# A change to a kernel

A Trainium2 kernel in Tile. Each change is traced through the code before it is run; then its result is given, and at the end why.

## The inputs

From the reference program:

~~~python
D_MODEL = 2048
BATCH = 1
SEQ = 512
DEPTH = 1
DEC_BATCH = 8
DEC_SEQ = 16
PAST_LEN = 512
CHUNK = 64
Q_BLOCK = 128
A_HEADS = 8
A_DK = 64
A_DV = 2 * A_DK
A_WIDTH = A_HEADS * A_DV
B_HEAD = 64
B_WIDTH = D_MODEL - A_WIDTH
B_HEADS = B_WIDTH // B_HEAD
W_RANK = 64
A_RANK = 64
G_RANK = 128
RW_COLS = 3 * B_WIDTH + W_RANK + A_RANK + G_RANK
RW_SPLITS = [B_WIDTH, 2 * B_WIDTH, 3 * B_WIDTH, 3 * B_WIDTH + W_RANK, 3 * B_WIDTH + W_RANK + A_RANK]
IN_COLS = 3 * A_WIDTH + RW_COLS
D_FF = 5632
FFN_CONV = 3
EPS = 1e-6
GN_EPS = 64e-5
kernel_name = 'hymba_diffattn_rwkv7_convffn_stream'
_first_inputs = setup_inputs
_narrow_inputs = setup_inputs
~~~

The reference program's inputs, by name, type and shape:

~~~text
x_prompt: float32 [1, 512, 2048]
x_sample: float32 [8, 16, 2048]
c_prompt: float32 [1, 2048]
c_sample: float32 [8, 2048]
cache_k: float32 [1, 8, 512, 8, 128]
cache_v: float32 [1, 8, 512, 8, 128]
state_wkv: float32 [1, 8, 16, 64, 64]
state_shift: float32 [1, 8, 3328]
state_ffn_conv: float32 [1, 8, 2, 11264]
w_ada: float32 [1, 2048, 12288]
b_ada: float32 [1, 12288]
g_pre_mix: float32 [1, 2048]
g_post_mix: float32 [1, 2048]
g_pre_ffn: float32 [1, 2048]
g_post_ffn: float32 [1, 2048]
w_in: float32 [1, 2048, 6400]
lam_q1: float32 [1, 64]
lam_k1: float32 [1, 64]
lam_q2: float32 [1, 64]
lam_k2: float32 [1, 64]
g_subln: float32 [1, 128]
mu_shift: float32 [1, 3328]
w0: float32 [1, 1024]
w_w2: float32 [1, 64, 1024]
a0: float32 [1, 1024]
w_a2: float32 [1, 64, 1024]
w_g2: float32 [1, 128, 1024]
k_k: float32 [1, 1024]
k_a: float32 [1, 1024]
r_k: float32 [1, 16, 64]
ln_x_w: float32 [1, 1024]
ln_x_b: float32 [1, 1024]
w_out: float32 [1, 2048, 2048]
w_up: float32 [1, 2048, 11264]
w_conv_ffn: float32 [1, 3, 11264]
w_down: float32 [1, 5632, 2048]
~~~

## The kernel

This version passes the check below. Parts that the changes do not touch are left out, as marked.

~~~python
import math
from contextlib import ExitStack
import concourse.bass as bass
import concourse.tile as tile
from concourse import mybir
from concourse._compat import with_exitstack
F32 = mybir.dt.float32
F16 = mybir.dt.float16
I32 = mybir.dt.int32
AF = mybir.ActivationFunctionType
ALU = mybir.AluOpType
AX = mybir.AxisListType
P = 128
D = 2048
KD = 16
TP = 512
NS = 8
TS = 16
T = TP + NS * TS
HN = ((0, 384), (384, 640))
HF = ((320, 640), (0, 320))
DFF = 5632
NPAIR = DFF // P
SECS = (6, 6, 6, 2, 6, 6, 6, 6)
HT = T // 2
NPE = 6
WS = 3
WF = 4
WH = 5
RING = 5
NE = 2
EPS = 1e-6
GN_EPS = 64e-5
SW = 64.0
SH = 16.0
INV = 1.0 / (SW * SH)
LAM_INIT = 0.8 - 0.6 * math.exp(-0.3 * 0)
C_DEC = math.exp(-0.5)
V_BADA = 0
V_GPM = 96
V_GPO = 112
V_GPF = 128
V_GPOF = 144
V_MU = 160
V_W0 = 186
V_A0 = 194
V_KK = 202
V_KA = 210
V_RK = 218
V_LNW = 226
V_LNB = 234
V_GSUB = 242
NV = V_GSUB + 1
C_BONE = 0
C_CEN = 128
C_MP = 256
C_MS = 320
C_SM = 384
C_DP = 386
C_DS = 450
C_SEL = 530
C_NEG = 539
C_LM = 795
C_E16 = 797
NC = 813
C_ID = NC
# ... lines 67 to 96 left out
class Interleave:
    SLACK = 0.4
    class Task:
        def __init__(self, gen, prio, t):
            self.gen, self.prio, self.t, self.want, self.held, self.send = gen, prio, t, None, [], None
    def __init__(self):
        self.on = False
        self.clk = 0.0
        self.eng = {"A": 0.0, "V": 0.0}
        self.cur = None
        self.tasks = []
        self.mk = None
        self.busy_pump = False
    def start(self, banks):
        self.on = True
        self.free_at = {b: 0.0 for b in banks}
        self.pinned = set()
    def off(self):
        self.on = False
    def pe(self, cost):
        self.clk += cost
        if self.cur:
            self.cur.t = self.clk + 0.2
    def op(self, e, cost):
        s = max(self.eng[e], self.cur.t if self.cur else self.clk)
        self.eng[e] = s + cost
        if self.cur:
            self.cur.t = self.eng[e] + 0.12
    def wait(self, us):
        if self.cur:
            self.cur.t = max(self.cur.t, self.clk) + us
    def spawn(self, gen, prio, t=None):
        if t is None:
            t = self.cur.t if self.cur else self.clk
        self.tasks.append(self.Task(gen, prio, t))
        self.tasks.sort(key=lambda z: z.prio)
    def take(self):
        b = min((b for b in self.free_at if b not in self.pinned), key=lambda b: self.free_at[b])
        self.pinned.add(b)
        return b
    def unpin(self, b):
        self.pinned.discard(b)
        self.free_at[b] = self.cur.t if self.cur else self.clk
    def ready(self, z, now):
        w = z.want
        if callable(w):
            return w()
        if z.t + self.SLACK > now:
            return False
        n = w[1] if isinstance(w, tuple) else (w or 0)
        return n <= sum(1 for b, t in self.free_at.items() if b not in self.pinned and t + self.SLACK <= now)
    def resume(self, z):
# ... lines 149 to 159 left out
        prev, self.cur = self.cur, z
# ... lines 161 to 167 left out
        z.held = []
        self.cur = prev
    def pump(self):
        if not self.on or self.cur:
            return
        go = True
        while go:
            go = False
            for z in list(self.tasks):
                if self.ready(z, self.clk):
                    self.resume(z)
                    go = True
                    break
    def step(self):
        assert self.tasks
        self.pump()
        self.clk += 0.1
    def drain(self, cond):
        while not cond():
            self.step()
@with_exitstack
def layer_kernel(ctx: ExitStack, tc: tile.TileContext, xT, cT, vecs, consts, lamv, wada1, wada2,
                 winT, lora, sshT, wkv0, ckT, cvN, woutT, wupT, wdnT, chist, cwT,
                 yT, kTo, vTo, wkvp, wkvs, shTo, cvo):
    nc = tc.nc
    uid = [0, 0]
    def nm(s):
        uid[0] += 1
        return f"{s}_{uid[0]}"
    S = Interleave()
    MUL, ADD, SUB = ALU.mult, ALU.add, ALU.subtract
    def free(o):
        n = 1
        for d in o.shape[1:]:
            n *= d
        return n
    def mm(out, lhsT, rhs, start, stop):
        nc.tensor.matmul(out, lhsT, rhs, start=start, stop=stop, skip_group_check=True)
        n = free(out)
        if rhs.dtype == F16:
            S.pe(n / 2400 + 0.002)
        else:
            m = out.shape[0]
            S.pe(max(64, n) * 4 / 2400 / (4 if m <= 32 else 2 if m <= 64 else 1) + 0.005)
    def act(out, in_, func, scale=1.0, bias=0.0, accum=None):
        if accum is None:
            nc.scalar.activation(out, in_, func, scale=scale, bias=bias)
        else:
            nc.scalar.activation(out, in_, func, scale=scale, bias=bias, accum_out=accum)
        S.op("A", free(out) * 0.833e-3 + 0.22)
    def tt(out, a, b, op):
        nc.vector.tensor_tensor(out, a, b, op)
        S.op("V", free(out) * 1.04e-3 + 0.07)
    def ts(out, a, s1, s2=None, op0=ALU.mult, op1=None):
        if op1 is None:
            nc.vector.tensor_scalar(out, a, s1, None, op0)
        else:
            nc.vector.tensor_scalar(out, a, s1, s2, op0, op1)
        S.op("V", free(out) * 0.55e-3 + 0.07)
    def stt(out, a, s, b, op0, op1):
        nc.vector.scalar_tensor_tensor(out, a, s, b, op0, op1)
        S.op("V", free(out) * 1.04e-3 + 0.07)
    def cpy(out, a, psum=False):
        nc.vector.tensor_copy(out, a)
        S.op("V", free(out) * (1.04e-3 if psum else 0.55e-3) + 0.07)
    def rec(out, a):
        nc.vector.reciprocal(out, a)
        S.op("V", free(out) * 6.5e-3 + 0.07)
    def rmax(out, a):
        nc.vector.reduce_max(out, a, axis=AX.X)
        S.op("V", free(a) * 1.04e-3 + 0.07)
    cp = ctx.enter_context(tc.tile_pool(name="cp", bufs=1))
    dr = ctx.enter_context(tc.tile_pool(name="dr", bufs=1, space=bass.MemoryType.DRAM))
    pp = ctx.enter_context(tc.tile_pool(name="pp", bufs=1, space=bass.MemoryType.PSUM))
    wp = ctx.enter_context(tc.tile_pool(name="wp", bufs=1))
    ap_ = ctx.enter_context(tc.tile_pool(name="ap", bufs=1))
    def bank(i):
        return pp.tile([P, 512], F32, tag=f"b{i}", name=nm("ps"))
    S.mk = bank
    class Rot:
        def __init__(self, ids):
            self.ids, self.i = ids, 0
        def __call__(self):
            b = bank(self.ids[self.i % len(self.ids)])
            self.i += 1
            return b
    ident = cp.tile([P, P], F32, name="ident")
    ones = cp.tile([P, P], F32, name="ones")
    ggm = cp.tile([P, KD, 9], F32, name="ggm")
    gsf = cp.tile([P, KD, 9], F32, name="gsf")
    shf = cp.tile([P, KD, 9], F32, name="shf")
    ggf = cp.tile([P, KD, 9], F32, name="ggf")
    mxd = [dr.tile([P, 2, T], F16, name=f"mxd{i}") for i in range(KD)]
    x1d = dr.tile([P, KD, T], F32, name="x1d")
    def split(hl, st, n):
        act(hl[:, 0, :n], st[:, :n], AF.Copy, scale=SW)
        stt(hl[:, 1, :n], st[:, :n], SW, hl[:, 0, :n], MUL, SUB)
    wpools = [(wp, WS)]
    def unit(src, n):
        st = wp.tile([P, 1024], F32, tag="ws", bufs=WS, name=nm("ws"))
        nc.sync.dma_start(st[:, :n], src)
        hl = wp.tile([P, 2, 1024], F16, tag="wh", bufs=WH, name=nm("wh"))
        split(hl, st, n)
        return hl
    def gstep(ps, it, rhs, n0, n1, first, last):
        hl, kk, k = it
        n = n1 - n0
        wh_, wl_ = hl[:, 0, kk * P:(kk + 1) * P], hl[:, 1, kk * P:(kk + 1) * P]
        rh, rl = rhs(k, 0, n0, n1), rhs(k, 1, n0, n1)
        mm(ps[:, :n], wh_, rh, first, False)
        mm(ps[:, :n], wh_, rl, False, False)
        mm(ps[:, :n], wl_, rh, False, last)
    def gemm(ps, order, rhs, n0, n1):
        for i, it in enumerate(order):
            gstep(ps, it, rhs, n0, n1, i == 0, i == len(order) - 1)
            S.pump()
    def rsqrt(out, src, pool, tag):
        shp = list(src.shape)
        y = pool.tile(shp, F32, tag=tag + "y", name=nm("rsy"))
        t = pool.tile(shp, F32, tag=tag + "t", name=nm("rst"))
        hx = pool.tile(shp, F32, tag=tag + "h", name=nm("rsh"))
        ts(t.bitcast(I32), src.bitcast(I32), 1, None, ALU.arith_shift_right)
        ts(y.bitcast(I32), t.bitcast(I32), -1, 0x5F3759DF, MUL, ADD)
        ts(hx, src, -0.5)
        for it in range(3):
            tt(t, y, y, MUL)
            tt(t, t, hx, MUL)
            stt(out if it == 2 else y, t, 1.5, y, ADD, MUL)
    def split_act(hl, src, n0, n1):
        act(hl[:, 0, n0:n1], src, AF.Copy)
        tt(hl[:, 1, n0:n1], src, hl[:, 0, n0:n1], SUB)
    def sv(ap2):
        return ap2.rearrange("p (s t) -> p s t", t=TS)
    def sb(v):
        return v.unsqueeze(2).broadcast_to([P, NS, TS])
    hT = ap_.tile([P, KD, 2, T], F16, tag="A", name="hT")
    def rh_h(k, part, n0, n1):
        return hT[:, k, part, n0:n1]
    START = (49, 48, 24, 32, 40)
    mix_pool = ctx.enter_context(ExitStack())
    mc = mix_pool.enter_context(tc.tile_pool(name="mc", bufs=1))
    cst = mc.tile([P, NC], F32, name="cst")
    vec = mc.tile([P, NV], F32, name="vec")
    cta = mc.tile([P, KD, 32], F32, name="cta")
    ssh = mc.tile([P, 26, NS], F32, name="ssh")
    sho = mc.tile([P, 26, 9], F32, name="sho")
    w0h = mc.tile([P, 8], F32, name="w0h")
    a0h = mc.tile([P, 8], F32, name="a0h")
    nkk_v = mc.tile([P, 8], F32, name="nkk_v")
    ka2 = mc.tile([P, 8], F32, name="ka2")
    kb2 = mc.tile([P, 8], F32, name="kb2")
    gsub = mc.tile([P, 1], F32, name="gsub")
    lam = mc.tile([P, 1], F32, name="lam")
    dpl = mc.tile([P, 64], F32, name="dpl")
    dsl = mc.tile([P, 80], F32, name="dsl")
    lpa = mix_pool.enter_context(tc.tile_pool(name="lpa", bufs=1))
    def ext_tile():
        return lpa.tile([P, 1 + TP + NS * (TS + 1)], F32, tag="ext", bufs=3, name=nm("ext"))
    def ext_s(e):
        return e[:, 1 + TP:].rearrange("p (s t) -> p s t", t=TS + 1)
    def ext_mix(pool, e, idx, tag):
        es = ext_s(e)
        x = pool.tile([P, T], F32, tag=tag, name=nm(tag))
# ... lines 331 to 342 left out
    with ExitStack() as sx:
        sp = sx.enter_context(tc.tile_pool(name="sp", bufs=1))
        cin = sp.tile([P, KD, 9], F32, name="cin")
        gsm = sp.tile([P, KD, 9], F32, name="gsm")
        shm = sp.tile([P, KD, 9], F32, name="shm")
        lam_in = sp.tile([P, 4, 64], F32, name="lam_in")
        xs = [sp.tile([P, T], F32, name=f"x_{j}") for j in range(KD)]
# ... lines 350 to 359 left out
        cth = sp.tile([P, KD, 9], F32, name="cth")
        act(cth, cin, AF.Tanh, scale=0.5)
        ts(cth, cth, 0.5, 0.5, MUL, ADD)
        tt(cta[:, :, 0:9], cth, cin, MUL)
        acc = sp.tile([P, T], F32, name="sqs")
        for j in range(KD):
            sq = acc if j == 0 else sp.tile([P, T], F32, tag="sq", bufs=3, name=nm("sq"))
# ... lines 367 to 372 left out
        ms = sp.tile([P, 5], F32, name="ms")
        rs = sp.tile([P, 5], F32, name="rs")
        ts(ms, stb[:, 0:5], 1.0 / D, EPS, MUL, ADD)
        rsqrt(rs, ms, sp, "rq")
        rb = sp.tile([P, T], F32, name="rb")
        for n0, n1 in HN:
# ... lines 379 to 382 left out
        b1 = sp.tile([P, KD], F32, name="b1")
        g16 = sp.tile([P, KD], F32, name="g16")
# ... lines 385 to 393 left out
        for j in range(KD):
# ... lines 395 to 398 left out
            for a in range(4):
                w = sp.tile([P, 1024], F32, tag="wa", bufs=8, name=nm("wa"))
# ... lines 401 to 404 left out
            asb = sp.tile([P, 256], F32, tag="asb", bufs=2, name=nm("asb"))
# ... lines 406 to 411 left out
            xn = sp.tile([P, T], F32, tag="xn", bufs=2, name=nm("xn"))
            tt(xn, xs[j], rb, MUL)
            hf = sp.tile([P, T], F32, tag="hf", bufs=2, name=nm("hf"))
            act(hf[:, 0:TP], xn[:, 0:TP], AF.Identity, scale=gsm[:, j, 0:1], bias=shm[:, j, 0:1])
            tt(sv(hf[:, TP:T]), sv(xn[:, TP:T]), sb(gsm[:, j, 1:9]), MUL)
            tt(sv(hf[:, TP:T]), sv(hf[:, TP:T]), sb(shm[:, j, 1:9]), ADD)
            split_act(hT[:, j], hf, 0, T)
            for n, ci in enumerate(START):
                hl, kk = units0[ci], j % 8
                wh_, wl_ = hl[:, 0, kk * P:(kk + 1) * P], hl[:, 1, kk * P:(kk + 1) * P]
                for r in range(2):
                    o = pbank[ci][:, 0:TP] if r == 0 else sbank[ci]
                    n0, n1 = (0, TP) if r == 0 else (TP, T)
                    first = j == 0 and (r == 0 or n == 0)
                    mm(o, wh_, rh_h(j, 0, n0, n1), first, False)
                    mm(o, wh_, rh_h(j, 1, n0, n1), False, False)
                    mm(o, wl_, rh_h(j, 0, n0, n1), False, j == KD - 1)
        ts(w0h, vec[:, V_W0:V_W0 + 8], 0.5)
        ts(a0h, vec[:, V_A0:V_A0 + 8], 0.5)
# ... lines 431 to 434 left out
        lpr = sp.tile([P, 2, 64], F32, name="lpr")
        lsm = sp.tile([P, 2], F32, name="lsm")
        tt(lpr, lam_in[:, 0:4:2, :], lam_in[:, 1:4:2, :], MUL)
        nc.vector.reduce_sum(lsm, lpr, axis=AX.X)
        act(lsm, lsm, AF.Exp)
        stt(lam, lsm[:, 0:1], LAM_INIT, lsm[:, 1:2], ADD, SUB)
        lco = sp.tile([P, 2], F32, name="lco")
        lam1 = sp.tile([P, 1], F32, name="lam1")
        ts(lam1, lam, -1.0, -1.0, MUL, ADD)
        for j in range(2):
            stt(lco[:, j:j + 1], cst[:, C_LM + j:C_LM + j + 1], lam1, ones[:, 0:1], MUL, ADD)
        ts(dpl, cst[:, C_DP:C_DP + 64], lco[:, 0:1])
        ts(dsl, cst[:, C_DS:C_DS + 80], lco[:, 1:2])
        for ci in START:
            e = ext_tile()
            act(e[:, 1:1 + TP], pbank[ci][:, 0:TP], AF.Copy, scale=INV)
            act(ext_s(e)[:, :, 1:TS + 1], sv(sbank[ci]), AF.Copy, scale=INV)
            first_ext[ci] = e
            if ci == 49:
                sg = ext_mix(lpa, e, ci - 24, "SG")
                act(sg, sg, AF.Tanh, scale=0.5)
                ts(sg, sg, 0.5, 0.5, MUL, ADD)
            elif ci == 48:
                tw = ext_mix(lpa, e, ci - 24, "TW")
                act(tw[0:64, :], tw[0:64, :], AF.Tanh)
    lp = mix_pool.enter_context(tc.tile_pool(name="lp", bufs=1, reuse_waits="tile"))
    man = ctx.enter_context(ExitStack())
    man.enter_context(tc.manual_schedule(engines={mybir.EngineType.PE}))
    S.start([2, 3, 4, 5, 6, 7])
    gb = Rot([0, 1])
    fl = set()
    def in_chunk(ci, evac):
        us = [unit(winT[ci, :, u * 1024:(u + 1) * 1024], 1024) for u in range(2)]
        order = [(us[k // 8], k % 8, k) for k in range(KD)]
        for h, (n0, n1) in enumerate(HN):
            ps = gb()
            gemm(ps, order, rh_h, n0, n1)
            evac(h, n0, n1, ps)
    def rw_in(ci):
        e = ext_tile()
        def ev(h, n0, n1, ps):
            if h == 0:
                act(e[:, 1:385], ps[:, 0:384], AF.Copy, scale=INV)
            else:
                act(e[:, 385:513], ps[:, 0:128], AF.Copy, scale=INV)
                act(ext_s(e)[:, :, 1:TS + 1], sv(ps[:, 128:256]), AF.Copy, scale=INV)
        in_chunk(ci, ev)
        return e
    HS = (slice(0, 64), slice(64, 128))
    HB = (slice(0, 32), slice(64, 96))
    HK = (slice(32, 64), slice(96, 128))
    HB16 = (slice(0, 16), slice(64, 80))
    NB = 10
    wrow = lp.tile([P, 20], F32, name="wrow")
    nc.vector.memset(wrow, 1.0)
    zer = lp.tile([P, T], F32, tag="pts", name="zer")
    nc.vector.memset(zer, 0.0)
    tds = [dr.tile([2 * NB, 32, 2, 32], F32, name=f"td{i}") for i in range(2)]
    for z in tds:
        nc.gpsimd.dma_start(z.rearrange("b (q t) u j -> (b q) (t u j)", q=4), zer[0:8 * NB, 0:512])
    v16 = lambda z: z.rearrange("p (b t) -> p b t", t=16)
    v32 = lambda z: z.rearrange("p (b t) -> p b t", t=32)
    segs = {}
    def on_halves(pst, fn):
        for (n0, n1), ps in zip(HN, pst):
            fn(ps[:, :n1 - n0], n0, n1)
    class Seg:
        def __init__(self):
            self.AR = lp.tile([P, NB, 64], F32, tag="AR", bufs=2, name=nm("AR"))
            self.GB = lp.tile([P, NB, 128], F32, tag="GB", bufs=2, name=nm("GB"))
            self.VT = lp.tile([P, NB, 64], F32, tag="VT", bufs=2, name=nm("VT"))
    def rwkv(c, er, ek, ev):
# ... lines 507 to 512 left out
        xv = ext_mix(lp, ev, 16 + c, "xv")
        fl.add(("ext", c))
        if c > 1:
            yield lambda: ("out", c - 2) in fl
        wl = lp.tile([P, 256], F32, tag="lora", bufs=2, name=nm("lora"))
        nc.sync.dma_start(wl, lora[c])
        L0 = lp.tile([P, T], F32, tag="L0", name=nm("L0"))
        L1 = lp.tile([P, T], F32, tag="L1", name=nm("L1"))
        th = lp.tile([P, T], F32, tag="th", name=nm("th"))
        nk = lp.tile([P, T], F32, tag="nk", name=nm("nk"))
        t2 = lp.tile([P, T], F32, tag="t2", name=nm("t2"))
        dcol = lp.tile([P, 24], F32, tag="dcol", bufs=2, name=nm("dcol"))
        bo = lp.tile([P, T], F32, tag="bo", bufs=2, name=nm("bo"))
        S.wait(3.0)
        pst = yield 2
        on_halves(pst, lambda ps, n0, n1: mm(ps, wl[0:64, 0:P], tw[0:64, n0:n1], True, True))
# ... lines 529 to 534 left out
        cur, nxt = L1, L0
# ... lines 536 to 543 left out
        act(Dc, L1, AF.Exp, scale=-0.5 * C_DEC)
        act(Rc, L1, AF.Exp, scale=0.5 * C_DEC)
# ... lines 546 to 548 left out
        sq = lp.tile([P, T], F32, tag="t2", name=nm("sq"))
# ... lines 550 to 557 left out
        act(t2, th, AF.Identity, scale=ka2[:, c:c + 1], bias=kb2[:, c:c + 1])
# ... lines 559 to 564 left out
        def bonus():
            pst = yield 2
            on_halves(pst, lambda ps, n0, n1: mm(ps, cst[:, C_BONE:C_BONE + P], t2[:, n0:n1], True, True))
            on_halves(pst, lambda ps, n0, n1: tt(bo[:, n0:n1], xv[:, n0:n1], ps, MUL))
            fl.add(("bonus", c))
        S.spawn(bonus(), 1)
        S.spawn(chain(c, wl, dcol, bo), 0)
        for s in range(2):
# ... lines 573 to 575 left out
            AR, GB, VT = sg_.AR, sg_.GB, sg_.VT
            BT = lp.tile([P, NB, 64], F32, tag="BT", name=nm("BT"))
# ... lines 578 to 599 left out
            gd = dr.tile([2 * NB, 32, 32], F32, tag="gd", bufs=2, name=nm("gd"))
# ... lines 601 to 632 left out
    def inverse(c, s, gd):
        GB, VT = segs[c, s].GB, segs[c, s].VT
        td = tds[s]
        S.wait(4.0)
        yield 0
        AU = lp.tile([4 * NB, 16, 16], F32, tag="AU", bufs=2, name=nm("AU"))
        TU = lp.tile([4 * NB, 2, 16, 16], F32, tag="TU", bufs=2, name=nm("TU"))
# ... lines 640 to 642 left out
        X = TU[:, 0]
        tuf = TU.rearrange("p u t j -> p (u t j)")
        nc.gpsimd.memset(tuf, 0.0)
        nc.gpsimd.memset(tuf[:, 0:256:17], 1.0)
        S.wait(4.0)
        yield 0
        for k in range(15):
            n, m = 15 - k, k + 1
            tm = lp.tile([4 * NB, 64], F32, tag="fs", bufs=2, name=nm("fs"))
# ... lines 652 to 656 left out
        for d in range(2):
            o = slice(16 * d, 16 * d + 16)
            for u in range(2):
                nc.sync.dma_start(td[:, o, u, o], TU[2 * NB * d:2 * NB * d + 2 * NB, u])
        S.wait(4.0)
        yield 0
        for h in range(2):
            nc.sync.dma_start(VT[HB[h]], td[NB * h:NB * h + NB].rearrange("b t u j -> t b (u j)"))
        S.wait(4.0)
        yield 0
        ps, = yield 1
        UT = lp.tile([P, NB, 16], F32, tag="UT", name=nm("UT"))
# ... lines 669 to 674 left out
        ps, = yield 1
# ... lines 676 to 690 left out
    def first(sg_, i, pc, rhs_s, w):
        N = 64 * w
        def vrep(h):
            v = sg_.VT[HK[h], i, :]
            return v if w == 1 else v.unsqueeze(1).broadcast_to([32, w, 64])
        for h in range(2):
            mm(pc[HB[h], 0:N], sg_.AR[HS[h], i, 0:32], rhs_s(h), True, False)
        for h in range(2):
            mm(pc[HK[h], 0:N], ident[HK[h], HK[h]], vrep(h), True, True)
        for h in range(2):
            mm(pc[HB[h], 0:N], sg_.GB[HK[h], i, 0:32], vrep(h), False, True)
    def streams(c, ys, dcol):
        sn = lp.tile([P, NS, 64], F32, tag="sn", name=nm("sn"))
# ... lines 704 to 706 left out
        GB, AR = sg_.GB, sg_.AR
        for q in range(4):
# ... lines 709 to 711 left out
            XV = lp.tile([P, 128], F32, tag="XVs", name=nm("XVs"))
# ... lines 713 to 731 left out
    def chain(c, wl, dcol, bo):
# ... lines 733 to 736 left out
        ys = lp.tile([P, T], F32, tag="ys", bufs=2, name=nm("ys"))
        S.spawn(streams(c, ys, dcol), 1)
        St = lp.tile([P, 64], F32, tag="S", bufs=3, name=nm("S"))
# ... lines 740 to 743 left out
        for b in range(16):
# ... lines 745 to 749 left out
            GB, AR = sg_.GB, sg_.AR
            pc, = yield 1
            first(sg_, i, pc, lambda h: St[HS[h], :], 1)
            XV = lp.tile([P, 64], F32, tag="XV", bufs=2, name=nm("XV"))
# ... lines 754 to 757 left out
            S2 = lp.tile([P, 64], F32, tag="S", bufs=3, name=nm("S"))
# ... lines 759 to 766 left out
        S.cur.t = max(S.cur.t, S.clk + 0.2)
# ... lines 768 to 777 left out
        sq = lp.tile([P, T], F32, tag="t3", name=nm("sqy"))
# ... lines 779 to 783 left out
        vs = lp.tile([P, 10], F32, tag="vs", name=nm("vs"))
        vr = lp.tile([P, 10], F32, tag="vr", name=nm("vr"))
        ts(vs, vp[:, 0:10], 1.0 / 64, GN_EPS, MUL, ADD)
        rsqrt(vr, vs, lp, "vq")
        for n0, n1 in HN:
# ... lines 789 to 794 left out
        act(ys, ys, AF.Identity, scale=vec[:, V_LNW + c:V_LNW + c + 1], bias=vec[:, V_LNB + c:V_LNB + c + 1])
# ... lines 796 to 800 left out
        hl = lp.tile([P, T], F32, tag="t3", name=nm("hl")).bitcast(F16).rearrange("p (u t) -> p u t", u=2)
# ... lines 802 to 804 left out
    qbd = [lp.tile([P, NS, 32], F32, name=f"qbd{i}") for i in range(2)]
    for z in qbd:
        nc.vector.memset(z, 0.0)
    def softmax(s_ps, n, pt, D_out, dmask, extra):
        mx = lp.tile([P, 2], F32, tag="mx", bufs=3, name=nm("mx"))
        sm = lp.tile([P, 2], F32, tag="sm", bufs=3, name=nm("sm"))
# ... lines 811 to 820 left out
        ts(D_out, dmask, sm[:, 0:1])
        S.wait(0.7)
    def sub_norm(osb, n, tag):
        ssq = lp.tile([P, n], F32, tag="ssq" + tag, name=nm("ssq"))
        rr = lp.tile([P, n], F32, tag="rr" + tag, name=nm("rr"))
        for i in range(n):
            jk = lp.tile([P, P], F32, tag="jk" + tag, name=nm("jk"))
# ... lines 828 to 831 left out
        for i in range(n):
            dg = lp.tile([P, P], F32, tag="dga" + tag, bufs=2, name=nm("dga"))
            ts(dg, ident, rr[:, i:i + 1])
            dgs.append(dg)
        S.wait(0.7)
        return dgs
    ring_src = [src for h in range(8) for g in range(2)
                for src in [ckT[h, 4 * g + i] for i in range(4)] + [cvN[h, g, k] for k in range(4)]]
    ring = []
    def ring_fill(n):
        if n < len(ring_src):
            z = lp.tile([P, 512], F32, tag="ckv", bufs=RING, name=nm("ckv"))
            src = ring_src[n]
            nc.sync.dma_start(z if len(src.shape) == 2 else z.rearrange("p (i d) -> p i d", d=P), src)
            ring.append((z, max(S.clk, S.cur.t if S.cur else 0.0) + 4.0))
    for n in range(RING):
        ring_fill(n)
    def attn_streams(h, qb, kT, vtk):
        osb = lp.tile([P, 2, P], F32, tag="osbs", name=nm("osbs"))
        for g in range(2):
# ... lines 852 to 863 left out
            nw = lp.tile([P, P], F32, tag="nw", name=nm("nw"))
            tt(nw, sp2[:, 0:P], cst[:, C_NEG + g * P:C_NEG + (g + 1) * P], ADD)
            pt = lp.tile([P, T], F32, tag="pts", name=nm("pts"))
            Dm = lp.tile([P, 80], F32, tag="Dms", name=nm("Dms"))
# ... lines 868 to 872 left out
            aT = lp.tile([P, 5, 80], F32, tag="aTs", name=nm("aTs"))
# ... lines 874 to 892 left out
        om = lp.tile([P, NS * TS], F32, tag="oms", name=nm("oms"))
        act(sv(om), tp[:, 0:256].rearrange("p (s t) -> p s t", t=32)[:, :, 0:16], AF.Copy, scale=gsub[:, 0:1])
        hl = lp.tile([P, 2, NS * TS], F16, tag="hls", name=nm("hls"))
# ... lines 896 to 898 left out
    def attn_prompt(h, g, osb, qT, kT, vtk):
        for q in range(g, 8, 2):
# ... lines 901 to 904 left out
            pt = lp.tile([P, 512], F32, tag=f"ptp{g}", name=nm("ptp"))
            Dm = lp.tile([P, 64], F32, tag=f"Dmp{g}", name=nm("Dmp"))
# ... lines 907 to 912 left out
            aT = lp.tile([P, 4, 64], F32, tag=f"aTp{g}", name=nm("aTp"))
# ... lines 914 to 925 left out
    def attn_prompt_end(h, osb):
        yield lambda: ("apq", h, 0) in fl and ("apq", h, 1) in fl
        om = ext_tile() if h == ALT else lp.tile([P, T], F32, tag="vT", name=nm("om"))
# ... lines 929 to 934 left out
        hl = lp.tile([P, TP], F32, tag="ptp0", name=nm("hlp")).bitcast(F16).rearrange("p (u t) -> p u t", u=2)
# ... lines 936 to 939 left out
    ALT = 6
    def attention(h, qb, qT, kT, vT):
        if h:
            yield lambda: attended(h - 1)
        vtk = lp.tile([P, 5, P], F32, tag="vtk", name=nm("vtk"))
# ... lines 945 to 949 left out
        osb = lp.tile([P, 4, P], F32, tag="osbp", name=nm("osbp"))
# ... lines 951 to 955 left out
    def attn_in(h):
# ... lines 957 to 959 left out
        else:
            qT = lp.tile([P, TP], F32, tag="qT", name=nm("qT"))
            kT = lp.tile([P, T], F32, tag="kT", name=nm("kT"))
            vT = lp.tile([P, T], F32, tag="vT", name=nm("vT"))
        def ev_q(hf, n0, n1, ps):
            if hf == 0:
                act(qT[:, 0:384], ps[:, 0:384], AF.Copy, scale=INV)
            else:
                act(qT[:, 384:512], ps[:, 0:128], AF.Copy, scale=INV)
                for m in range(2):
                    act(qb[HS[m], :, 16 * m:16 * m + 16], sv(ps[HS[m], 128:256]), AF.Copy, scale=INV)
        def ev_to(dst):
            def f(hf, n0, n1, ps):
                act(dst[:, n0:n1], ps[:, :n1 - n0], AF.Copy, scale=INV)
            return f
        in_chunk(16 + h, ev_to(vT))
        in_chunk(8 + h, ev_to(kT))
        in_chunk(h, ev_q)
        nc.gpsimd.dma_start(kTo[h], kT)
        nc.gpsimd.dma_start(vTo[h], vT)
        S.spawn(attention(h, qb, qT, kT, vT), 2)
    comps = [(0, ggm, V_GPO, "gt"), (1, shf, 0, "sh"), (2, gsf, V_GPF, "sc"), (3, ggf, V_GPOF, "gt")]
    def ada():
        for i, out, g_off, kind in comps:
            acc = lp.tile([P, 512], F32, tag="acc", name=nm("acc"))
            for k in range(KD):
                ws = []
                for u in range(2):
                    w = wp.tile([P, 1024], F32, tag="ws", bufs=WS, name=nm("wa"))
                    nc.sync.dma_start(w, wada2[i, k, u])
                    ws.append(w)
                S.wait(6.0)
                ab, = yield 1
                for u in range(2):
# ... lines 994 to 997 left out
                    cpy(acc, ab, psum=True)
                else:
                    tt(acc, acc, ab, ADD)
                S.wait(5.5)
                yield 0
            tp, = yield 1
            for s in range(4):
                mm(tp[:, s * P:(s + 1) * P], acc[:, s * P:(s + 1) * P], ident, True, True)
            src = tp.rearrange("p (s g i) -> p g s i", s=4, g=4)[:, :, :, 0:9]
            bb = vec[:, V_BADA + 16 * (i + 2):V_BADA + 16 * (i + 3)].rearrange("p (g s) -> p g s", s=4)
# ... lines 1008 to 1013 left out
            tt(out, out, vec[:, g_off:g_off + KD].unsqueeze(2).broadcast_to([P, KD, 9]), MUL)
        fl.add("ada")
    S.spawn(ada(), 3)
    S.spawn(rwkv(0, first_ext[24], first_ext[32], first_ext[40]), 0)
    nr, na = 1, 0
    while nr < 8 or na < 8:
        can_r = nr < 8 and ("ext", nr - 1) in fl
        can_a = na < min(8, nr) and (
            na == 0 or (("ext", 7) in fl if na == ALT else attended(na - 1 - (na == ALT + 1))))
        if can_r and (nr <= na + 1 or nr == na + 2 and not can_a):
# ... lines 1024 to 1029 left out
        else:
            S.step()
    S.drain(lambda: attended(6))
    mt = ap_.tile([P, KD, 2, T], F16, tag="A", name="mt")
    there = [k for k in range(KD) if ("out", k - 8) in fl or ("as", k) in fl and ("ap", k) in fl]
    KORD = there + [k for k in range(KD) if k not in there]
    NT = len(there)
    def rh_m(k, part, n0, n1):
        return mt[:, k, part, n0:n1]
    def out_units(j):
        us = [unit(woutT[j, :, u * 1024:(u + 1) * 1024], 1024) for u in range(2)]
        return [(us[k // 8], k % 8, k) for k in KORD]
    def load_mt(ks):
        for k in ks:
            nc.sync.dma_start(mt[:, k], mxd[k])
    load_mt(there)
    early = {}
    for j in range(NE):
        order = out_units(j)
        for hf in range(2):
            early[j, hf] = (order, None)
    for hf in range(2):
        n0, n1 = HF[hf]
# ... lines 1053 to 1061 left out
    load_mt(KORD[NT:])
    nc.gpsimd.dma_start(shTo, sho)
    mix_pool.close()
    hp = ctx.enter_context(tc.tile_pool(name="hp", bufs=1, reuse_waits="tile"))
    FB = hp.tile([P, 7, 8, 2, HT], F16, tag="B", name="FB")
    op_pool = ctx.enter_context(ExitStack())
    op = op_pool.enter_context(tc.tile_pool(name="op", bufs=1, reuse_waits="tile"))
    mo = op.tile([P, KD, T], F32, name="mo")
    class SumSq:
        def __init__(self, pool, tags=("qa", "sq", "rbt"), ps=None):
            self.pool, self.acc, self.tags, self.ps, self.n = pool, None, tags, ps, 0
        def add(self, src):
            first = self.acc is None and self.ps is None
            sq = self.pool.tile([P, HT], F32, tag=self.tags[not first], bufs=2, name=nm("sq"))
            act(sq, src, AF.Square)
            if self.ps is not None:
                return sq
            if first:
                self.acc = sq
            else:
                nc.gpsimd.tensor_tensor(self.acc, self.acc, sq, ADD)
        def sum(self, sq, first, last):
            for i in range(5):
                mm(self.ps[0:64, i:i + 1], sq[:, 64 * i:64 * i + 64], ones[:, 0:1], first and i == 0, last)
        def rstd(self, ps=None):
            if self.ps is None:
                self.ps = ps
                self.sum(self.acc, True, True)
            rs = self.pool.tile([64, 5], F32, tag="rs", bufs=2, name=nm("rs"))
            ms = self.pool.tile([64, 5], F32, tag="ms", bufs=2, name=nm("ms"))
            ts(ms, self.ps[0:64, 0:5], 1.0 / D, EPS, MUL, ADD)
            rsqrt(rs, ms, self.pool, "nq")
            return rs
        def rows(self, ps, rs):
            for i in range(5):
                mm(ps[:, 64 * i:64 * i + 64], rs[:, i:i + 1].broadcast_to([64, P]), ident[0:64, 0:64], True, True)
            rb = self.pool.tile([P, HT], F32, tag=self.tags[2], bufs=2, name=nm("rbt"))
            act(rb, ps[:, :HT], AF.Copy)
            return rb
    def gate_add(out, src, res, gg, n0, n1):
        p1 = min(n1, TP) - n0
        stt(out[:, 0:p1], src[:, 0:p1], gg[:, 0:1], res[:, 0:p1], MUL, ADD)
        if n1 > TP:
            tt(sv(src[:, p1:n1 - n0]), sv(src[:, p1:n1 - n0]), sb(gg[:, 1:9]), MUL)
            tt(out[:, p1:n1 - n0], src[:, p1:n1 - n0], res[:, p1:n1 - n0], ADD)
    def form(i, k, src):
        split_act(FB[:, i, k], src, 0, HT)
    def post_mix(hf, sums):
        n0, n1 = HF[hf]
        S.wait(2.0)
        yield 0
        ps, = yield 1
        rs = sums.rstd(ps)
        ps, = yield 1
        rb = sums.rows(ps, rs)
        yield 0
        if hf:
            pi, = yield ("pin", 1)
            sums = SumSq(op, ps=bank(pi))
        else:
            sums = SumSq(op)
        for j in range(KD):
            xt = op.tile([P, HT], F32, tag="xt", bufs=3, name=nm("xt"))
            nc.sync.dma_start(xt, xT[:, j, n0:n1])
            m = mo[:, j, n0:n1]
            tt(m, m, rb, MUL)
            gate_add(m, m, xt, ggm[:, j, :], n0, n1)
            nc.sync.dma_start(x1d[:, j, n0:n1], m)
            t0 = S.cur.t
            sq = sums.add(m)
            if hf:
                yield 0
                sums.sum(sq, j == 0, j == KD - 1)
            S.cur.t = t0
            if j % 2:
                yield 0
        S.wait(2.0)
        yield 0
        if hf:
# ... lines 1141 to 1144 left out
            rs = sums.rstd(ps)
        ps, = yield 1
        rb = sums.rows(ps, rs)
        for j in range(KD):
            m = mo[:, j, n0:n1]
            tt(m, m, rb, MUL)
            p1 = min(n1, TP) - n0
            act(m[:, 0:p1], m[:, 0:p1], AF.Identity, scale=gsf[:, j, 0:1], bias=shf[:, j, 0:1])
            if n1 > TP:
                z = sv(m[:, p1:])
                tt(z, z, sb(gsf[:, j, 1:9]), MUL)
                tt(z, z, sb(shf[:, j, 1:9]), ADD)
            if hf == 0:
                form(j // 8, j % 8, m)
        if hf:
            q = [[mo[:, j, a:b] for a, b in HF] for j in range(KD)]
            sub = nc.gpsimd.tensor_tensor
            for k in range(8):
                (b11, b12), (b21, b22) = q[k], q[8 + k]
                (sub if k % 2 else tt)(b11, b12, b11, SUB)
                form(3, k, b11)
            for k in range(8):
                (b11, b12), (b21, b22) = q[k], q[8 + k]
                sub(b12, b22, b12, SUB)
                form(5, k, b12)
            for k in range(8):
                form(2, k, q[8 + k][1])
            for k in range(8):
                (b11, b12), (b21, b22) = q[k], q[8 + k]
                sub(b22, b22, b11, SUB)
                form(4, k, b22)
            for k in range(8):
                (b11, b12), (b21, b22) = q[k], q[8 + k]
                sub(b21, b21, b22, SUB)
                form(6, k, b21)
        fl.add(("h2", hf))
    sums = [SumSq(op) for _ in HF]
    def out_done(j, hf, ps):
        n0, n1 = HF[hf]
        act(mo[:, j, n0:n1], ps[:, :HT], AF.Copy, scale=INV)
        sums[hf].add(mo[:, j, n0:n1])
    for hf, (n0, n1) in enumerate(HF):
        for j in range(NE):
            order, ps, pi = early[j, hf]
            for i, it in enumerate(order[NT:]):
                gstep(ps, it, rh_m, n0, n1, False, i == KD - NT - 1)
                S.pump()
            out_done(j, hf, ps)
            if pi is not None:
                S.free_at[pi] = S.eng["A"]
                S.pinned.discard(pi)
    for hf, (n0, n1) in enumerate(HF):
        nxt = out_units(NE)
        for j in range(NE, KD):
            order = nxt
            if j + 1 < KD:
                nxt = out_units(j + 1)
            ps = gb()
            gemm(ps, order, rh_m, n0, n1)
            out_done(j, hf, ps)
        S.spawn(post_mix(hf, sums[hf]), 1, S.eng["A"])
    def product(ps, hl, i, first, last):
        for k in range(8):
            gstep(ps, (hl, k, k), lambda k, part, n0, n1: FB[:, i, k, part, :], 0, HT, first and k == 0, last and k == 7)
            S.pump()
    def wload(ci, u):
        st = wtile()
        nc.sync.dma_start(st, wupT[ci, :, u * 1024:(u + 1) * 1024])
        return st
    def wsplit(st):
        hl = wp.tile([P, 2, 1024], F16, tag="wh", bufs=WH, name=nm("wh"))
        split(hl, st, 1024)
        return hl
    def wtile():
        uid[1] += 1
        pool, bufs = wpools[uid[1] % len(wpools)]
        return pool.tile([P, 1024], F32, tag="ws", bufs=bufs, name=nm("ws"))
    S.drain(lambda: ("h2", 0) in fl)
    ea = ap_.tile([P, NPE, 2, HT], F32, tag="A", name="ea")
    for m in range(NPE):
        for u in range(2):
            ps = gb()
            product(ps, wsplit(wload(m, u)), u, True, True)
            act(ea[:, m, u], ps[:, :HT], AF.Copy, scale=INV)
    S.drain(lambda: not S.tasks)
    man.close()
    S.off()
    op_pool.close()
    fp = ctx.enter_context(tc.tile_pool(name="fp", bufs=1, reuse_waits="tile"))
    wpools += [(fp, WF), (fp, WF), (wp, WS), (fp, WF), (wp, WS), (fp, WF)]
    cwv = fp.tile([P, 264], F32, name="cwv")
    nc.sync.dma_start(cwv, cwT)
    EW = 2 + TP + NS * (TS + 2)
    ZW = EW - 2
    fb = Rot([2, 3, 4, 5, 6, 7, 0, 1])
    PS = TP - HT
    def half(t):
        return fp.tile([P, HT], F32, tag=t, bufs=2, name=nm(t))
    def up_pair(m, e1, e2):
        def to_first(fn, e):
            fn(e[:, 2 + HT:2 + TP], slice(0, PS), lambda z: z)
            fn(e[:, 2 + TP:].rearrange("p (s t) -> p s t", t=TS + 2)[:, :, 2:TS + 2], slice(PS, HT), sv)
        a11, a21, a22 = wload(m, 0), wload(44 + m, 0), wload(44 + m, 1)
        s1, s2 = wtile(), wtile()
        a12 = wload(m, 1)
        if m < NPE:
            p1 = ea[:, m, 0]
            to_first(lambda o, r, v: nc.gpsimd.tensor_tensor(o, v(ea[:, m, 0, r]), v(ea[:, m, 1, r]), ADD), e1)
        else:
            p1 = half("p1")
            a = fb()
            product(a, wsplit(a11), 0, True, True)
            act(p1, a[:, :HT], AF.Copy, scale=INV)
        nc.gpsimd.tensor_tensor(s1, a21, a22, ADD)
        c = fb()
        product(c, wsplit(s1), 3, True, True)
        p5 = half("p5")
        act(p5, c[:, :HT], AF.Copy, scale=INV)
        nc.gpsimd.tensor_tensor(a21, a11, a21, SUB)
        d = fb()
        product(d, wsplit(a21), 5, True, True)
        tt(s2, s1, a11, SUB)
        b = fb()
        product(b, wsplit(s2), 4, True, True)
        q, t = half("q"), half("t")
        stt(q, b[:, :HT], INV, p1, MUL, ADD)
        stt(t, d[:, :HT], INV, q, MUL, ADD)
        tt(e2[:, 2:2 + HT], t, p5, ADD)
        if m >= NPE:
            product(a, wsplit(a12), 1, False, True)
            to_first(lambda o, r, v: act(o, v(a[:, r]), AF.Copy, scale=INV), e1)
        tt(a12, a12, s2, SUB)
        product(c, wsplit(a12), 2, False, True)
        stt(e1[:, 2:2 + HT], c[:, :HT], INV, q, MUL, ADD)
        product(d, wsplit(a22), 6, False, True)
        to_first(lambda o, r, v: stt(o, v(d[:, r]), INV, v(q[:, r]), MUL, ADD), e2)
    m0 = 0
    f = None
    for si, npair in enumerate(SECS):
        acts = []
        hist = fp.tile([P, 2, 6, 2 * NS], F32, tag="hist", bufs=1, name=nm("hist"))
        last2 = fp.tile([P, 2, 6, 2 * (NS + 1)], F32, tag="last2", bufs=1, name=nm("last2"))
        for gv in range(2):
            nc.sync.dma_start(hist[:, gv, 0:npair, :], chist[:, 44 * gv + m0:44 * gv + m0 + npair, :])
        for m in range(npair):
            es2 = []
            for gv in range(2):
                e = fp.tile([P, EW], F32, tag="fe", bufs=3, name=nm("fe"))
                nc.gpsimd.memset(e[:, 0:2], 0.0)
                es = e[:, 2 + TP:].rearrange("p (s t) -> p s t", t=TS + 2)
                nc.gpsimd.tensor_copy(es[:, :, 0:2], hist[:, gv, m, :].rearrange("p (s t) -> p s t", t=2))
                es2.append(e)
            up_pair(m0 + m, *es2)
            z = []
            for gv, e in enumerate(es2):
                ci = 44 * gv + m0 + m
                es = e[:, 2 + TP:].rearrange("p (s t) -> p s t", t=TS + 2)
                nc.gpsimd.tensor_copy(last2[:, gv, m, 0:2], e[:, TP:TP + 2])
                nc.gpsimd.tensor_copy(last2[:, gv, m, 2:].rearrange("p (s t) -> p s t", t=2),
                                      es[:, :, TS:TS + 2])
                zt = fp.tile([P, EW], F32, tag="z", bufs=3, name=nm("z"))
                cw = [cwv[:, 88 * j + ci:88 * j + ci + 1] for j in range(3)]
                zv = zt[:, 0:ZW]
                act(zv, e[:, 0:ZW], AF.Copy, scale=cw[0])
                stt(zv, e[:, 1:1 + ZW], cw[1], zv, MUL, ADD)
                stt(zv, e[:, 2:2 + ZW], cw[2], zv, MUL, ADD)
                z.append(zt)
            zg = z[0][:, 0:ZW]
            act(zg, zg, AF.Silu)
            stt(zg, zg, SH, z[1][:, 0:ZW], MUL, MUL)
            ah = fp.tile([P, 2, T], F16, tag="act", bufs=7, name=nm("act"))
            split_act(ah, z[0][:, 0:TP], 0, TP)
            zz = z[0][:, TP + 2:].rearrange("p (s t) -> p s t", t=TS + 2)[:, :, 0:TS]
            act(sv(ah[:, 0, TP:T]), zz, AF.Copy)
            tt(sv(ah[:, 1, TP:T]), zz, sv(ah[:, 0, TP:T]), SUB)
            acts.append(ah)
        for gv in range(2):
            nc.gpsimd.dma_start(cvo[:, 44 * gv + m0:44 * gv + m0 + npair, :], last2[:, gv, 0:npair, :])
        rh_a = lambda k, part, n0, n1: acts[k][:, part, n0:n1]
        def down_units(j):
            st = wtile()
            n = npair * P
            nc.sync.dma_start(st[:, :n], wdnT[j, :, m0 * P:m0 * P + n])
            hl = wp.tile([P, 2, 1024], F16, tag="wh", bufs=WH, name=nm("wh"))
            split(hl, st, n)
            return [(hl, k, k) for k in range(npair)]
        f = f or ap_.tile([P, KD, T], F32, tag="A", name="f")
# ... lines 1332 to 1341 left out
        else:
            x1 = hp.tile([P, KD, T], F32, tag="B", name="x1")
# ... lines 1344 to 1367 left out
    xT = asc(x.reshape(T, KD, P).transpose(2, 1, 0))
# ... lines 1369 to 1395 left out
    return dict(xT=xT, cT=cT, vecs=vecs, consts=make_consts(), lamv=lamv, wada1=wada1, wada2=wada2, winT=winT,
                lora=lora, sshT=sshT, wkv0=wkv0, ckT=ckT, cvN=cvN, woutT=woutT, wupT=wupT, wdnT=wdnT, chist=chist, cwT=cwT)
_OUTS = [("yT", (P, KD, T)), ("kTo", (8, P, T)), ("vTo", (8, P, T)), ("wkvp", (8, P, 64)),
# ... lines 1399 to 1415 left out
def kernel(**inputs):
# ... lines 1417 to 1424 left out
    for name, a in lay.items():
        arrays[f"in_{name}"] = a
        args.append(nc.dram_tensor(f"in_{name}", a.shape, _mybir.dt.from_np(a.dtype), kind="ExternalInput").ap())
    for name, shape in _OUTS:
        args.append(nc.dram_tensor(f"out_{name}", shape, _mybir.dt.float32, kind="ExternalOutput").ap())
# ... lines 1430 to 1434 left out
~~~

## The check

Each version is built for the chip and then run in the instruction-level simulator with its race detector on. The run must end, and the outputs must be finite and agree with the reference within bounds. A version can fail by a data race, a semaphore race, a deadlock, NaN or inf, wrong values, a read of memory that it has not written, or a refusal by the build. The simulator fills memory that was never written with NaN and refuses most reads of bytes that still belong to an earlier tile. Tile gives a tile its slot at its first write; tiles of one tag take their slots in the order in which the code first writes them, while other ready work may be reordered; a deadlock over slots is found when the kernel is built. The race detector takes semaphore waits and drains, with what follows from them, as order. Queue order serves between TensorE's matmuls and transposes, except in the row-tile case below; on another engine it does not order a compute instruction's write after an earlier compute instruction's read, whatever the distance. It also counts as data races, when nothing orders them, two engines on one PSUM bank and 32-partition quadrant, reads included; two matmuls from different row tiles of one tiling mode into one bank and quadrant; and two Pool instructions in which different Q7 cores both read or both write the same 16 partitions, the cores being counted from each operand's start partition. A wait on an engine's compute instruction covers its earlier compute instructions. Most reads of SBUF or PSUM bytes last written under another tensor's name are refused, padding included.

## Change 1, to the kernel above

~~~diff
--- before.py
+++ after.py
@@ -23,7 +23,7 @@
 NPAIR = DFF // P
 SECS = (6, 6, 6, 2, 6, 6, 6, 6)
 HT = T // 2
-NPE = 6
+NPE = 4
 WS = 3
 WF = 4
 WH = 5
@@ -1145,7 +1145,9 @@
             rs = sums.rstd(ps)
         ps, = yield 1
         rb = sums.rows(ps, rs)
+        t0 = S.cur.t
         for j in range(KD):
+            S.cur.t = t0
             m = mo[:, j, n0:n1]
             tt(m, m, rb, MUL)
             p1 = min(n1, TP) - n0
@@ -1160,23 +1162,27 @@
             q = [[mo[:, j, a:b] for a, b in HF] for j in range(KD)]
             sub = nc.gpsimd.tensor_tensor
             for k in range(8):
+                S.cur.t = t0
                 (b11, b12), (b21, b22) = q[k], q[8 + k]
-                (sub if k % 2 else tt)(b11, b12, b11, SUB)
+                tt(b11, b12, b11, SUB)
+                sub(b12, b22, b12, SUB)
                 form(3, k, b11)
             for k in range(8):
-                (b11, b12), (b21, b22) = q[k], q[8 + k]
-                sub(b12, b22, b12, SUB)
-                form(5, k, b12)
-            for k in range(8):
+                S.cur.t = t0
                 form(2, k, q[8 + k][1])
-            for k in range(8):
                 (b11, b12), (b21, b22) = q[k], q[8 + k]
                 sub(b22, b22, b11, SUB)
-                form(4, k, b22)
-            for k in range(8):
-                (b11, b12), (b21, b22) = q[k], q[8 + k]
                 sub(b21, b21, b22, SUB)
-                form(6, k, b21)
+            yield 0
+            fl.add(("h2", 1))
+            for i, z in ((5, 0), (4, 3), (6, 2)):
+                for k in range(8):
+                    S.cur.t = t0
+                    form(i, k, q[8 * (z // 2) + k][z % 2])
+                    yield 0
+            return
+        S.cur.t = max(S.eng["A"], S.eng["V"])
+        yield 0
         fl.add(("h2", hf))
     sums = [SumSq(op) for _ in HF]
     def out_done(j, hf, ps):
@@ -1219,13 +1225,27 @@
         uid[1] += 1
         pool, bufs = wpools[uid[1] % len(wpools)]
         return pool.tile([P, 1024], F32, tag="ws", bufs=bufs, name=nm("ws"))
+    ea = ap_.tile([P, NPE, 4, HT], F32, tag="A", name="ea")
+    first_half = [(m, u, gv) for m in range(NPE) for u in range(2) for gv in range(2)]
+    loads = [(44 * gv + m, u) for m, u, gv in first_half] * 2
+    hls = []
+    def next_unit():
+        if loads:
+            hls.append(wsplit(wload(*loads.pop(0))))
+        return hls.pop(0)
+    hls.append(wsplit(wload(*loads.pop(0))))
     S.drain(lambda: ("h2", 0) in fl)
-    ea = ap_.tile([P, NPE, 2, HT], F32, tag="A", name="ea")
-    for m in range(NPE):
-        for u in range(2):
-            ps = gb()
-            product(ps, wsplit(wload(m, u)), u, True, True)
-            act(ea[:, m, u], ps[:, :HT], AF.Copy, scale=INV)
+    for m, u, gv in first_half:
+        ps = bank(gv)
+        product(ps, next_unit(), u, u == 0, True)
+        act(ea[:, m, 2 * gv + u], ps[:, :HT], AF.Copy, scale=INV)
+    S.drain(lambda: ("h2", 1) in fl)
+    for m, u, gv in first_half:
+        ps = bank(gv)
+        product(ps, next_unit(), 3 - u, u == 0, u == 1)
+        if u:
+            c = ea[:, m, 2 * gv]
+            stt(c, ps[:, :HT], INV, c, MUL, ADD)
     S.drain(lambda: not S.tasks)
     man.close()
     S.off()
@@ -1244,17 +1264,18 @@
         def to_first(fn, e):
             fn(e[:, 2 + HT:2 + TP], slice(0, PS), lambda z: z)
             fn(e[:, 2 + TP:].rearrange("p (s t) -> p s t", t=TS + 2)[:, :, 2:TS + 2], slice(PS, HT), sv)
+        if m < NPE:
+            for e, z in ((e1, 0), (e2, 2)):
+                to_first(lambda o, r, v: nc.gpsimd.tensor_copy(o, v(ea[:, m, z + 1, r])), e)
+                nc.gpsimd.tensor_copy(e[:, 2:2 + HT], ea[:, m, z])
+            return
         a11, a21, a22 = wload(m, 0), wload(44 + m, 0), wload(44 + m, 1)
         s1, s2 = wtile(), wtile()
         a12 = wload(m, 1)
-        if m < NPE:
-            p1 = ea[:, m, 0]
-            to_first(lambda o, r, v: nc.gpsimd.tensor_tensor(o, v(ea[:, m, 0, r]), v(ea[:, m, 1, r]), ADD), e1)
-        else:
-            p1 = half("p1")
-            a = fb()
-            product(a, wsplit(a11), 0, True, True)
-            act(p1, a[:, :HT], AF.Copy, scale=INV)
+        p1 = half("p1")
+        a = fb()
+        product(a, wsplit(a11), 0, True, True)
+        act(p1, a[:, :HT], AF.Copy, scale=INV)
         nc.gpsimd.tensor_tensor(s1, a21, a22, ADD)
         c = fb()
         product(c, wsplit(s1), 3, True, True)
@@ -1270,9 +1291,8 @@
         stt(q, b[:, :HT], INV, p1, MUL, ADD)
         stt(t, d[:, :HT], INV, q, MUL, ADD)
         tt(e2[:, 2:2 + HT], t, p5, ADD)
-        if m >= NPE:
-            product(a, wsplit(a12), 1, False, True)
-            to_first(lambda o, r, v: act(o, v(a[:, r]), AF.Copy, scale=INV), e1)
+        product(a, wsplit(a12), 1, False, True)
+        to_first(lambda o, r, v: act(o, v(a[:, r]), AF.Copy, scale=INV), e1)
         tt(a12, a12, s2, SUB)
         product(c, wsplit(a12), 2, False, True)
         stt(e1[:, 2:2 + HT], c[:, :HT], INV, q, MUL, ADD)
~~~

### Trace

**Step 1. The diff, hunk by hunk.**
- `NPE` goes from 6 to 4, the number of leading FFN pairs computed before the manual section closes.
- In `post_mix`, `t0 = S.cur.t` is saved and written back for each `j`. This is bookkeeping of the Python model.
- The `if hf:` tail of `post_mix` has merged loops over `b11, b12, b21, b22`. The forms of FB slots 3 and 2 come first, then the flag `("h2", 1)`, then slots 5, 4 and 6 from a table `(i, z)`, then `return`.
- For hf 0, `S.cur.t` is set to the engine maxima and a yield comes before the flag.
- `ea` becomes `[P, 4, 4, HT]` with tag "A". `first_half`, `loads`, `hls` and `next_unit` are new, and two product loops use `bank(gv)` (tags b0 and b1).
- `up_pair` returns early for `m < NPE`, after Pool copies from `ea`. The `p1`/`a` path becomes unconditional.
- The `a12` product and its evacuation also become unconditional.

**Step 2. The `t0` lines.** `S.cur.t` feeds `ready` and the estimates, `free_at` among them, so it changes where instructions are traced and which banks the tasks get. Semaphores come from tile accesses. `resume` is partly left out, but no printed line turns `t` into data.

**Step 3. Pool operands in the tail.** `q[j]` holds `mo[:, j, 320:640]` and `mo[:, j, 0:320]`, called b·1 and b·2. `tt(b11, b12, b11, SUB)` gives T1 = B12−B11. `sub(b12, b22, b12, SUB)` gives T3 = B22−B12. The order matters here because `tt` reads b12 before `sub` overwrites it; Tile records that write-after-read between VectorE and Pool. All operands are fp32 in SBUF.

**Step 4. Second loop.** `form(2, k, q[8 + k][1])` reads the original B22. Then b22 := b22−b11 = T2, and b21 := b21−b22 = B21−T2. For k=0, k=4 and k=7 the indices run 8, 12 and 15. These are the same values as before the change.

**Step 5. The form table.** The source is `q[8 * (z // 2) + k][z % 2]`, which decodes as z=0 → b11, z=1 → b12, z=2 → b21, z=3 → b22.
- `(4, 3)`: slot 4 gets b22 = T2, as in the old `form(4, k, b22)`.
- `(6, 2)`: slot 6 gets b21, as in the old `form(6, k, b21)`.
- `(5, 0)`: slot 5 gets `q[k][0]`, which is b11 = T1. The old line was `form(5, k, b12)`, which is T3.

Could b11 hold T3 at that moment? The only write to b11 in the tail is `tt(b11, b12, b11, SUB)`, so it holds B12−B11. T3 lies in b12, and after the change no form reads b12. Slot 5 therefore becomes a copy of slot 3.

**Step 6. Does the use of slot 5 make up for it?** In `up_pair`, Pool forms a21 := a11−a21, then `product(d, wsplit(a21), 5, True, True)`. Write A11 = a11, A21 and A22 for the weights.
- s1 = A21+A22, so p5 = (A21+A22)(B12−B11).
- s2 = s1−A11, times slot 4 = T2. q = A11·B11 + s2·T2.
- t = d + q, and e2 second half = t + p5.

The identity needs d = (A11−A21)(B22−B12). Taking scalars A11=1, A21=A22=0, B22=b: s2=−1, T2 = b−B12+B11. Then q = B11−b+B12−B11 = B12−b. With T3, d = b−B12 and the sum is 0, which is correct. With T1, d = B12−B11 and the sum is 2·B12−b−B11, which is not 0. Nothing in `up_pair` changed to compensate. The later line `product(d, wsplit(a22), 6, False, True)` adds onto the same d, so e2's other half is wrong too.

**Step 7. How many pairs use it?** Pairs m = 0..3 return early. Pairs 4..43, forty of forty-four, run `product(d, ..., 5, ...)`. Their e2 goes into `z[1]`, the down product, and also into `last2` → `cvo`.

**Step 8. The early pairs' algebra.** First loop, m=0: (u,gv) = (0,0), (0,1), (1,0), (1,1). Slot 0 goes with A1, giving `ea[0,0]` = A1·B11. u=1 accumulates slot 1, giving `ea[0,1]` = A1·B11+A2·B21. Second loop: slot 3 with A1, then slot 2 with A2, plus `ea[..., 2*gv]`, gives A1·B12+A2·B22. In `up_pair`, z=0 goes to e1 and z=2 to e2; `z + 1` goes to `to_first`, matching HF[0] = (320, 640). Correct.

**Step 9. Accumulating through a fresh `bank(gv)`.** u=1 has start False, on a new tile with the same tag. Do the bits survive? Gates 0 and 1 alternate banks 0 and 1, and the scheduler tasks use banks 2 to 7. No other `first_mm` reaches that bank between, and the Trainium skill's PSUM page says ScalarE reads or writes do not change the bits. The sum is therefore right on the chip. TensorE queue order and the tile release order the ACT read of u=0 before the u=1 matmul. Whether the simulator counts the accumulation as a read under an old name is not shown; this stays an open risk.

**Step 10. Unit queue.** `loads` has 32 entries. One is taken before the drain, then one per `next_unit` until empty, with 32 pops in all. At most two units are live against WH=5. The order (44·gv+m, u) matches `first_half` in both passes.

**Step 11. Space and lifetime of `ea`.** 4·4·320·4 = 20480 bytes, below `f` in the same tag (16·640·4 = 40960). Its first write comes after the last `mt` gemm in trace order. Every `ea` slice is written before the Pool copies read it. `fl.add(("h2", 1))` comes after slots 3 and 2 are formed, and `S.drain(lambda: not S.tasks)` still precedes `op_pool.close()`, so the remaining forms are traced before `mo` is released.

**Step 12. Weighing.** The slot 5 source is wrong on every schedule, finite, and enters forty pairs of the FFN and `cvo`. The fresh-tile accumulation in step 9 would be met earlier if the simulator refused it, but no line shows that. The forecast is finite outputs that disagree with the reference.

Verdict before the run: it gives wrong values (chance of passing: 3 in 100).

### Result

The version read memory that it had not written, or went out of bounds.

~~~text
RuntimeError: Attempt to read data for psum tensor ps_3468_21263 (id: 1104) accessed memory that's potentially conflicting with
  - ps_3462_21201 (line 245, id: 1102)
~~~

## Trying a fix

Step 9 left this open: `ps_3468_21263` is the u=1 tile of `bank(gv)`, accumulating without a start onto the sum owned by `ps_3462_21201`, allocated at line 245, six names earlier. One tile must span both u. Steps 5 and 6 found slot 5's wrong source.

~~~diff
--- before.py
+++ after.py
@@ -1176,5 +1176,5 @@
             yield 0
             fl.add(("h2", 1))
-            for i, z in ((5, 0), (4, 3), (6, 2)):
+            for i, z in ((5, 1), (4, 3), (6, 2)):
                 for k in range(8):
                     S.cur.t = t0
@@ -1230,4 +1230,5 @@
     loads = [(44 * gv + m, u) for m, u, gv in first_half] * 2
     hls = []
+    pair = {}
     def next_unit():
         if loads:
@@ -1237,10 +1238,14 @@
     S.drain(lambda: ("h2", 0) in fl)
     for m, u, gv in first_half:
-        ps = bank(gv)
+        if u == 0:
+            pair[gv] = bank(gv)
+        ps = pair[gv]
         product(ps, next_unit(), u, u == 0, True)
         act(ea[:, m, 2 * gv + u], ps[:, :HT], AF.Copy, scale=INV)
     S.drain(lambda: ("h2", 1) in fl)
     for m, u, gv in first_half:
-        ps = bank(gv)
+        if u == 0:
+            pair[gv] = bank(gv)
+        ps = pair[gv]
         product(ps, next_unit(), 3 - u, u == 0, u == 1)
         if u:
~~~

Both u products of one gv now use one tile, in both loops, so accumulation stays under one name and Tile orders the ScalarE read between them. Two tiles are live, one in b0 and one in b1, and no task takes those banks. Slot 5 gets B22−B12 again, so the identity closes. A later slot or race fault hidden by the stop remains possible, but none is visible. Chance of passing: 88 in 100.

The patched version passed the check.

The run confirms that the last patch, with both edits in, passes the whole check; the patched version was not run on a chip. It cures the refusal by giving each sum one owner, where the physical bank stays the same, and it mends slot 5, a real error of values. Only the first loop has a ScalarE read between its two products; the second loop evacuates once, with the VectorE `stt` after u=1. Neither edit was tested alone, nor was the second loop's. Nothing of the change is given up, and no further place shows.

## Why change 1 failed

The deciding rule is the check's own: most reads of bytes last written under another tensor's name are refused, and an accumulating matmul counts as one of them. Before the change each early product started its own sum with `True, True`, and Pool added the two results.

On a chip the sum would come out right. The skill's PSUM page says ScalarE accesses leave `has_written` alone, and tasks take banks 2 to 7. Only the checker objects to this pair.

The trace in hindsight. Step 9 reached the place, then left it: "Whether the simulator counts the accumulation as a read under an old name is not shown". The check's text refuses most reads under another name, and a matmul without `first_mm` onto set bits adds to old data. Comparing `ps = bank(gv)` inside the `u` loop with `u == 0` as the start flag would have settled it. Step 9 settled the chip's arithmetic only, and step 12 then ranked the later fault first.

Steps 5 to 7 hold on a recount, though the values they foresee were never run: the simulator stopped earlier, and the patched version takes slot 5 from `b12`.

The sums in steps 8, 10 and 11 stand.

To carry over. When an accumulation group is split over loop trips, check that every matmul with the start flag off writes the same tile object as the one that started it; a new tile of the same tag and bank is refused by name even where the bank's bits would carry the sum.
